# A change to a kernel

A Trainium2 kernel in raw Bass. Each change is traced through the code before it is run; then its result is given, and at the end why.

## The inputs

From the reference program:

~~~python
D_MODEL = 1024
BATCH = 1
SEQ = 1024
DEPTH = 1
DEC_BATCH = 1
DEC_SEQ = 1024
PAST_LEN = 128
HEAD_DIM = 64
HEADS_PER_GROUP = 4
ATTN_PATTERNS = ((128, 1), (512, 4), (2048, 16))
N_ATTN_HEADS = HEADS_PER_GROUP * len(ATTN_PATTERNS)
ATTN_WIDTH = N_ATTN_HEADS * HEAD_DIM
ATTN_OUT_WIDTH = HEADS_PER_GROUP * HEAD_DIM
ROPE_DIM = HEAD_DIM // 4
ROPE_THETA = 500000.0
POOL_WINDOWS = (2, 4, 8, 16)
POOL_WIDTH = D_MODEL // 2
POOL_GROUP = POOL_WIDTH // len(POOL_WINDOWS)
IN_WIDTH = POOL_WIDTH + 3 * ATTN_WIDTH
D_FF = -(-8 * D_MODEL // (3 * 256)) * 256
BLOCK_Q = 64
NORM_EPS = 1e-6
kernel_name = "gated_pool_dilated_attn_encoder"
_drawn_inputs = setup_inputs
def setup_inputs(seed: int = 0) -> dict:
    key = jax.random.key(seed)
    ks = jax.random.split(key, 18)
    f32 = jnp.float32
    def dense(k, shape, fan_in):
        return jax.random.normal(k, shape, f32) * (fan_in ** -0.5)
    def gain(k, shape):
        return 1.0 + 0.05 * jax.random.normal(k, shape, f32)
    return {
        "x_prompt": jax.random.normal(ks[0], (BATCH, SEQ, D_MODEL), f32),
        "x_sample": jax.random.normal(ks[1], (DEC_BATCH, DEC_SEQ, D_MODEL), f32),
        "norm_mix": gain(ks[2], (DEPTH, D_MODEL)),
        "w_in": dense(ks[3], (DEPTH, D_MODEL, IN_WIDTH), D_MODEL),
        "pool_maps": dense(ks[4], (DEPTH, len(POOL_WINDOWS), POOL_GROUP, POOL_GROUP), POOL_GROUP),
        "pool_scale": gain(ks[5], (DEPTH, POOL_WIDTH)),
        "w_up_pool": dense(ks[6], (DEPTH, POOL_WIDTH, D_MODEL), POOL_WIDTH),
        "w_up_attn": dense(ks[7], (DEPTH, ATTN_OUT_WIDTH, D_MODEL), ATTN_OUT_WIDTH),
        "w_gate": dense(ks[8], (DEPTH, D_MODEL, 2 * D_MODEL), D_MODEL),
        "b_gate": 0.02 * jax.random.normal(ks[9], (DEPTH, 2 * D_MODEL), f32),
        "w_out": dense(ks[10], (DEPTH, D_MODEL, D_MODEL), D_MODEL),
        "norm_ffn": gain(ks[11], (DEPTH, D_MODEL)),
        "w_ffn_gate": dense(ks[12], (DEPTH, D_MODEL, D_FF), D_MODEL),
        "w_ffn_up": dense(ks[13], (DEPTH, D_MODEL, D_FF), D_MODEL),
        "w_ffn_down": dense(ks[14], (DEPTH, D_FF, D_MODEL), D_FF),
        "norm_final": gain(ks[15], (D_MODEL,)),
    }
def setup_inputs(seed=0):
    import zlib
    import numpy as np
    out = dict(_drawn_inputs(seed))
    spreads = {}
    factors = {'b_gate': 8.0}
    for name, (base, spread) in spreads.items():
        noise = np.random.default_rng([zlib.crc32(name.encode()), seed]).standard_normal(out[name].shape)
        drawn = base * np.exp(spread * noise) if base else spread * noise
        out[name] = __import__('jax').numpy.asarray(drawn.astype(out[name].dtype))
    for name, factor in factors.items():
        out[name] = (out[name] * factor).astype(out[name].dtype)
    return out
~~~

## The kernel

This version passes the check below. Parts that the changes do not touch are left out, as marked.

~~~python
from contextlib import ExitStack
import numpy as np
import concourse.bass as bass
from concourse import mybir
F32 = mybir.dt.float32
F32R = mybir.dt.float32r
ALU = mybir.AluOpType
ACT = mybir.ActivationFunctionType
AX_X = mybir.AxisListType.X
P = 128
SEQS, T, D = 2, 1024, 1024
KD = D // P
TT = T // P
H2 = 512
HEAD, HPG, GROUPS = 64, 4, 3
# ... lines 16 to 21 left out
FF_TILES = FF // P
# ... lines 23 to 25 left out
UNITS = 2 * TT
# ... lines 27 to 34 left out
N_QK, N_VP = 6, GROUPS
# ... lines 36 to 39 left out
N_PAIRS = FF0 + FF_PAIRS
FRONT = 7 * FF0
N_PROD = 7 * N_PAIRS
KC = FF_TILES // 2
DOWN = (("A11", 0, True, ((0, 0),)), ("S1", 1, True, ((1, 1),)), ("S2", 0, False, ((0, 1),)),
# ... lines 45 to 52 left out
FINAL = (0, 2, 4, 6, 1, 3, 5, 7)
# ... lines 54 to 81 left out
N2_AFTER = {8 + v: [v - 1] for v in range(1, 8)}
N2_AFTER.update({17: [7, 8], 18: [9, 10], 19: [11, 12], 20: [13, 14]})
# ... lines 84 to 91 stand in the diff
    "s_full": N_UNITS, "s_read": N_UNITS, "negmax_ready": N_UNITS, "p_ready": N_UNITS, "pt_full": N_UNITS,
    "pt_ready": N_UNITS, "o_full": N_UNITS, "o_ready": N_UNITS,
# ... lines 94 to 97 left out
    "y_sum": TT, "yhi_ready": TT, "y_ready": TT, "wo_hi_ready": N_WO, "wo_ready": N_WO, "wo_used": 21,
    "out_full": OUT_ADDS, "x_added": OUT_ADDS + 32,
# ... lines 100 to 106 stand in the diff
                 "va_in0": 6, "va_in1": 6, "gst_stored0": 2 * N_SPILL, "gst_stored1": 2 * N_SPILL,
                 "rec_in0": 4, "rec_in1": 4, "wu_in0": 8, "wu_in1": 8, "gl_in0": 4, "gl_in1": 4,
                 "wo_in0": N_WO // 2, "wo_in1": N_WO // 2, "ff_stored0": 36, "ff_stored1": 30,
                 "a12_stored0": 6, "a12_stored1": 5})
DMA_SEMS.update({f"v_stored{g}": 4 for g in range(GROUPS)})
# ... lines 112 to 117 left out
def due(name, s, n):
    step = 16 if name in DMA_SEMS else 1
    return (s * PER_SEQ[name] + n) * step
# ... lines 121 to 135 left out
def chunks(g, b):
    lo, wid, tiles, _ = window(g, b)
    at = [v_tokens(g)[v] for v in tiles]
    assert min(at)[0] == lo and sum(n for _, n in at) == wid
    return [(first - lo, n) for first, n in at]
class Chain:
    def __init__(self, eng, sem):
        self.eng, self.sem, self.n = eng, sem, 0
    def link(self, ins):
        self.n += 1
        ins.then_inc(self.sem, 1)
        self.eng.wait_ge(self.sem, self.n)
def encoder(nc, x, w_in, maps, w_up_pool, w_up_attn, w_gate, w_out, w_fg, w_fu, w_fd,
# ... lines 149 to 151 left out
    with ctx:
        def sem(name):
            return ctx.enter_context(nc.semaphore(name))
        base = 16512
        def at(name, offset, shape, dt=F32):
            return nc.alloc_sbuf_tensor_at(name, [P] + shape, dt, offset=base + offset)
        SP_ = 28672
        S = at("S", 0, [4, 7, 2, 4, P], F32R)
        XR = 4 * SP_
        WR = XR + 32768
        WX = WR + 36864
        SR = WX + 20480
# ... lines 164 to 174 stand in the diff
        t_lo = [at(f"t_lo{r}", WR + 18432 + 4096 * r, [H2], F32R) for r in range(RING)]
# ... lines 176 to 183 stand in the diff
        V = [at(f"V_att{r}", XR + 16384 + 4608 * r, [9, P]) for r in range(2)]
        prob, probT = at("prob", XR + 25600, [2, 2, 256]), at("probT", XR + 29696, [4, P])
        gst = [at(f"gst{r}", WX + 2048 * r, [H2]) for r in range(2)]
        Uh, pw0, pw1 = (at(name, WX + 4096 + 2112 * n, [H2 + 16]) for n, name in enumerate(("Uh", "pw0", "pw1")))
        pool_hi, pool_lo = at("pool_hi", WX + 6208, [H2], F32R), at("pool_lo", WX + 8320, [H2], F32R)
# ... lines 189 to 206 left out
        wo_hi = [at(f"wo_hi{r}", o, [D], F32R) for r, o in enumerate(wo_at)]
        wo_lo = [at(f"wo_lo{r}", o + 4096, [D], F32R) for r, o in enumerate(wo_at)]
        xn2 = [at(f"xn2_{p}", WR + 16384 * (1 - p % 2), [2, D]) for p in range(4)]
        mixed2 = [[at(f"mixed2_{p}_{c}", o + 2048 * c, [4, P]) for c in range(4)]
                  for p, o in enumerate((S3_ + 4096, S2_, S3_ + 4096, WR + 8192))]
# ... lines 212 to 218 stand in the diff
        d_at = (WR + 8192, WR + 12288, WX + 8192, WX + 12288)
# ... lines 220 to 225 stand in the diff
            o = off[0]
            off[0] = o + (n + 31) // 32 * 32
# ... lines 228 to 235 stand in the diff
        ps = ctx.enter_context(nc.psum_tensor("ps", [P, 8, H2], F32))
# ... lines 237 to 249 stand in the diff
            [sems[f"{name}{r}"] for r in range(2)] for name in (
                "wraw_in", "qk_stored", "qa_in", "va_in", "gst_stored", "rec_in", "wu_in", "gl_in", "wo_in",
# ... lines 252 to 265 left out
        def half(h):
            return slice(h * H2, (h + 1) * H2)
        x_t = x.rearrange("s (t p) d -> s t p d", p=P)
        out_t = out.rearrange("s (t p) d -> s t p d", p=P)
        block = ctx.enter_context(nc.Block())
        @block.sync
        def _(sp):
# ... lines 273 to 278 left out
            def pair_columns(n):
# ... lines 280 to 291 left out
                return (w, P * i), (w, P * (i + KC))
            def load_pair(s, n):
                for j, (w, c) in enumerate(pair_columns(n)):
                    sp.dma_start(wraw_of(n)[:, :, j, :], w[:, :, c:c + P]).then_inc(wraw_in[n % 2], 16)
# ... lines 296 to 321 stand in the diff
                sp.dma_start(v_rows[g, half(h), P * j:P * j + P].rearrange("(b p) c -> p b c", p=P), vst[c][:, :, :]
                             ).then_inc(v_stored[g], 16)
            def store_spill(s, n, c):
# ... lines 325 to 328 left out
                    sp.wait_ge(sums_done, due("sums_done", s, 5 * n + 2 + c))
# ... lines 330 to 336 stand in the diff
            def load_v(s, p):
                g, c = p // 2, slice(P * (p % 2), P * (p % 2 + 1))
                dst, src = V[p % 2], v_rows[g][:, c]
                if p < 2:
                    sp.wait_ge(v_stored[0], due("v_stored0", s, 4))
                    sp.wait_ge(qk_ready, due("qk_ready", s, 24))
# ... lines 343 to 345 left out
                if g == 0:
                    sp.dma_start(dst[:, 0:7, :], src[RADIUS:T - RADIUS, :].rearrange("(j p) c -> p j c", p=P)
                                 ).then_inc(va_in[p % 2], 16)
                    sp.dma_start(dst[0:RADIUS, 7, :], src[0:RADIUS, :]).then_inc(va_in[p % 2], 16)
                    sp.dma_start(dst[0:RADIUS, 8, :], src[T - RADIUS:T, :]).then_inc(va_in[p % 2], 16)
# ... lines 351 to 362 left out
            def load_channels(s, e):
# ... lines 364 to 371 left out
                dst, src = (Uh[:, 8:8 + H2 + 8], slice(0, H2 + 8)) if h == 0 else (Uh[:, 0:8 + H2], slice(H2 - 8, T))
# ... lines 373 to 423 left out
            def load_rows(s, m):
# ... lines 425 to 429 left out
                sp.wait_ge(t_ready, due("t_ready", s, max(m - 3, N_PROD - 7)))
                if o == 0 and k == 0:
                    sp.wait_ge(prod_done, due("prod_done", s, N_PROD - 6))
                if o == 0 and k == 2:
                    sp.wait_ge(t_ready, due("t_ready", s, N_PROD - 1))
# ... lines 435 to 438 left out
                if o == 5:
                    sp.wait_ge(t_made, due("t_made", s, PAIR_SUMS + 2 * KC + k + 1))
                sp.dma_start(R[r][k][:, :], w_fd_r[c * KC + k][:, half(j)]).then_inc(r_in[q % 4], 16)
            def load_part(s, m):
                o, k = divmod(m - N_PROD, KC)
                r = (m - N_PROD) % 4
                if m >= N_PROD + 4:
# ... lines 446 to 452 stand in the diff
                        sp.wait_ge(t_ready, due("t_ready", s, 7 * n))
                        load_pair(s, n + 1)
# ... lines 455 to 470 left out
                    if m == 7 * SPILL0 + 2:
                        sp.wait_ge(vt_full, due("vt_full", s, 12))
                        sp.dma_start(maps_raw[:, :, :], maps.rearrange("g c d -> c g d")).then_inc(maps_in, 16)
# ... lines 474 to 513 left out
                for op in range(4, N_WO):
                    if op < 8:
                        for t in (2 * op - 8, 2 * op - 7):
                            sp.dma_start(X[:, t, :], x_t[s, t]).then_inc(xr_in, 16)
# ... lines 518 to 523 left out
                for i in range(steps - 1):
                    for n in (FF0 + 2 * i + 2, FF0 + 2 * i + 3):
                        sp.wait_ge(t_ready, due("t_ready", s, 7 * (n - 1)))
# ... lines 527 to 531 left out
                for m in range(N_PROD, N_OPS):
                    load_rows(s, m)
                    load_part(s, m)
                    if m == N_PROD + 3:
# ... lines 536 to 541 stand in the diff
                return ([a[:, c * H2:(c + 1) * H2].rearrange("p (k c) -> p k c", c=P) for a in xs for c in range(2)])
            def mix_first(s, w, p):
                s1, s2 = (mixed1, mixed2)[w][p][0][:, :, :], (mixed1, mixed2)[w][p][1][:, :, :]
                a11, a12, a21, a22 = parts_of([xb[p][0], xb[p][1]] if w == 0 else [xn2[p][:, 0, :], xn2[p][:, 1, :]])
                n = 16 * w + 4 * p
                pool.wait_ge(xn_ready, due("xn_ready", s, 8 * w + 2 * p + 2))
                if w == 0 and p == 2:
                    pool.wait_ge(tr_full, due("tr_full", s, 7))
                if w == 1 and p == 2:
                    pool.wait_ge(tr_full, due("tr_full", s, 35))
                nc.gpsimd.tensor_tensor(s1, a21, a22, ALU.add).then_inc(mix_made, 1)
                pool.wait_ge(mix_made, due("mix_made", s, n + 1))
                nc.gpsimd.tensor_tensor(s2, s1, a11, ALU.subtract).then_inc(mix_made, 1)
            def mix_last(s, w, p):
                s2, s3, s4 = ((mixed1, mixed2)[w][p][c][:, :, :] for c in range(1, 4))
                a11, a12, a21, a22 = parts_of([xb[p][0], xb[p][1]] if w == 0 else [xn2[p][:, 0, :], xn2[p][:, 1, :]])
                n = 16 * w + 4 * p
                nc.gpsimd.tensor_tensor(s3, a11, a21, ALU.subtract).then_inc(mix_made, 1)
                pool.wait_ge(mix_made, due("mix_made", s, n + 2))
                nc.gpsimd.tensor_tensor(s4, a12, s2, ALU.subtract).then_inc(mix_made, 1)
            def low_part(s, m, src):
                pool.wait_ge(thi_ready, due("thi_ready", s, m + 1))
                r = m % RING
                shape = (lambda a: a.rearrange("p (k c) -> p k c", c=P)) if len(src.shape) == 3 else (lambda a: a)
                nc.gpsimd.tensor_tensor(shape(t_lo[r][:, :]), src, shape(t_hi[r][:, :]).bitcast(F32), ALU.subtract
                                        ).then_inc(t_ready, 1)
# ... lines 568 to 611 left out
            def rows_sum(s, o, k):
# ... lines 613 to 616 left out
                if o == 1:
                    loaded(1)
                    pool.wait_ge(t_ready, due("t_ready", s, N_PROD + k + 1))
                    a, b, c = r1, r2, r1
                elif o == 2:
                    loaded(2)
                    pool.wait_ge(t_ready, due("t_ready", s, N_PROD + KC + k + 1))
                    a, b, c = r1, r3, r1
                elif o == 4:
                    pool.wait_ge(t_made, due("t_made", s, PAIR_SUMS + k + 1))
                    a, b, c = r2, r3, r2
                else:
                    pool.wait_ge(t_ready, due("t_ready", s, N_PROD + 2 * KC + k + 1))
                    a, b, c = r1, r3, r1
                nc.gpsimd.tensor_tensor(a, b, c, ALU.subtract).then_inc(t_made, 1)
# ... lines 632 to 638 left out
            def out_low(s, op):
                pool.wait_ge(wo_hi_ready, due("wo_hi_ready", s, op + 1))
                if op == 0:
                    pool.wait_ge(wu_ready, due("wu_ready", s, TT))
                r = SLOT_OF[op]
# ... lines 644 to 650 stand in the diff
                    mix_last(s, 0, p)
                for n in range(FF0):
# ... lines 653 to 677 left out
                for m in range(N_PROD, N_OPS):
                    o, k = divmod(m - N_PROD, KC)
                    o_next, k_next = divmod(m + 1 - N_PROD, KC)
                    if o_next in (1, 2, 4):
                        rows_sum(s, o_next, k_next)
# ... lines 683 to 688 stand in the diff
                    if m == N_PROD + 2:
                        third_sum(s, i)
                    if m == N_PROD + 3:
                        fourth_sum(s, i)
        @block.tensor
        def _(pe):
# ... lines 695 to 704 left out
            def part_transposes(s, w, fs):
                made = {"S1": 1, "S2": 2, "S3": 3, "S4": 4}
                for f in fs:
                    p, q = divmod(f, 7)
                    part = TR_ORDER[q]
                    b = TR_BANK[28 * w + f]
                    low, high = ((xb[p][0], xb[p][1]) if w == 0 else (xn2[p][:, 0, :], xn2[p][:, 1, :]))
                    m = (mixed1, mixed2)[w][p]
                    src = {"A11": low[:, 0:H2], "A12": low[:, H2:D], "A22": high[:, H2:D]}
                    pe.wait_ge(xn_ready, due("xn_ready", s, 8 * w + 2 * p + 2))
                    if part in made:
                        pe.wait_ge(mix_made, due("mix_made", s, 16 * w + 4 * p + made[part]))
                    bank_read(b)
                    for k in range(4):
                        tile = m[made[part] - 1][:, k, :] if part in made else src[part][:, k * P:(k + 1) * P]
                        ins = nc.tensor.transpose(ps[:, b, k * P:(k + 1) * P], tile, ident_sb[:, :])
                    ins.then_inc(tr_full, 1)
                    last[b] = ("s_ready", s, 28 * w + f + 1)
            def scores(s, unit):
                g, p, b = unit // UNITS, unit // TT, unit % TT
                lo, wid, _, _ = window(g, b)
# ... lines 726 to 864 left out
            def down_products(s, m):
                o, k = divmod(m - N_PROD, KC)
                part, group, begins, _ = DOWN[o]
                pe.wait_ge(t_ready, due("t_ready", s, m + 1))
                pe.wait_ge(d_ready, due("d_ready", s, m - N_PROD + 1))
                slot, d = m % RING, (m - N_PROD) % 4
                for t in range(4):
# ... lines 872 to 875 left out
                    ins = three(ps[:, b, :], y, (t_hi[slot][:, :], t_lo[slot][:, :]), begins and k == 0, k == KC - 1)
                    if t == 3:
                        ins.then_inc(prod_done, 1)
                    elif k == KC - 1:
                        ins.then_inc(down_full, 1)
# ... lines 881 to 887 stand in the diff
                        if m in VT_AFTER:
# ... lines 889 to 900 left out
                for t in OUT_ROUNDS[-1][0]:
                    for visit in range(len(VISITS) - 3, len(VISITS)):
                        out_products(s, visit, (t,))
                        part_transposes(s, 1, N2_LAST[t, visit])
                part_transposes(s, 1, range(N2_DONE, 28))
                for n in range(FF0, N_PAIRS):
                    for m in range(7 * n, 7 * n + 7):
                        pair_product(s, m)
# ... lines 909 to 914 stand in the diff
                             (edge_sb[:, :, :], edge)):
                act.dma_start(dst, src).then_inc(const_in, 16)
# ... lines 917 to 919 left out
            def stats(s, n, t, x_now, squares):
                nc.scalar.activation(squares[:, :], x_now, ACT.Square, accum_out=ss[:, t:t + 1]).then_inc(ss_ready, 1)
                act.wait_ge(ss_ready, due("ss_ready", s, n))
                nc.scalar.activation(std[:, t:t + 1], ss[:, t:t + 1], ACT.Sqrt,
                                     bias=eps[:, :], scale=1.0 / D).then_inc(std_ready, 1)
# ... lines 925 to 938 stand in the diff
            def operand_hi(s, m):
                r = m % RING
                if s or m >= RING:
                    act.wait_ge(prod_done, due("prod_done", s, max(m - RING + 1, 0)))
                dst = t_hi[r][:, :]
                if m >= N_PROD:
# ... lines 945 to 949 left out
                    else:
                        act.wait_ge(t_made, due("t_made", s, PAIR_SUMS + KC * (0, 0, 1, 1, 2, 0, 3)[o] + k + 1))
                else:
# ... lines 953 to 956 left out
                    if made:
                        act.wait_ge(t_made, due("t_made", s, 4 * n + made))
                    src = (w[:, 0:4, 0, :], t2[:, :, :], w[:, 4:8, 0, :], w[:, 0:4, 1, :], t1[:, :, :],
                           w[:, 4:8, 0, :], w[:, 4:8, 1, :])[o]
                    dst = blocks(dst)
                    if n == FF0 and o < RING:
                        act.wait_ge(tr_full, due("tr_full", s, 28 + N2_DONE))
                nc.scalar.copy(dst, src).then_inc(thi_ready, 1)
# ... lines 965 to 973 left out
            def first_result(s, n):
                act.wait_ge(prod_done, due("prod_done", s, 7 * n + 3))
                if n < SPILL0:
# ... lines 977 to 979 left out
                    dst = vT[0][:, :]
                else:
                    dst = gst[0][:, :]
# ... lines 983 to 992 left out
            def exp_unit(s, unit):
                wid = window(unit // UNITS, unit % TT)[1]
                act.wait_ge(negmax_ready, due("negmax_ready", s, unit + 1))
                for h in range(2):
                    ins = nc.scalar.activation(prob[:, unit % 2, h, 0:wid], masked[:, h, 0:wid], ACT.Exp,
                                               bias=o_st[:, unit % 4, 2 * HEAD + h:2 * HEAD + h + 1],
                                               scale=HEAD ** -0.5,
                                               accum_out=o_st[:, unit % 4, 2 * HEAD + 2 + h:2 * HEAD + 3 + h])
# ... lines 1001 to 1047 left out
            def sigmoid(s, j, a):
                r = j % 2
                act.wait_ge(gl_in[r], due(f"gl_in{r}", s, j // 2 + 1))
                nc.scalar.activation(gl[r][:, a, :], gl[r][:, a, :], ACT.Sigmoid,
                                     bias=b_g[:, 8 * a + j:8 * a + j + 1]).then_inc(sig_ready, 1)
# ... lines 1053 to 1073 left out
            def silu(s, n, c):
                h, j = RESULTS[c]
                i = (n - FF0) // 2
                if c == 0:
                    act.wait_ge(prod_done, due("prod_done", s, 7 * n + 3))
# ... lines 1079 to 1083 left out
                nc.scalar.activation(act_f[i % 2][:, j, h, :], ps[:, bank0(n) + c, :], ACT.Silu).then_inc(silu_done, 1)
# ... lines 1085 to 1092 left out
            def part_hi(s, m):
                d = m - N_PROD
                act.wait_ge(d_in[d % 4], due(f"d_in{d % 4}", s, d // 4 + 1))
                if d in (2, 3):
                    act.wait_ge(t_ready, due("t_ready", s, N_PROD))
                elif d > 3:
                    act.wait_ge(prod_done, due("prod_done", s, m - 3))
# ... lines 1100 to 1117 stand in the diff
                operand_hi(s, 2)
                for m in range(FRONT):
                    n, o = divmod(m, 7)
# ... lines 1121 to 1138 left out
                    if m == 7 * SPILL0 + 3:
                        round_maps(s)
# ... lines 1141 to 1146 stand in the diff
                        merge_scale(s, (m - MERGE0) // 6, [(m - MERGE0) % 2])
                    if m == MERGE0 + 4:
# ... lines 1149 to 1158 left out
                for j in range(TT):
# ... lines 1160 to 1168 left out
                    if j == 4:
                        act.dma_start(gain2[:, :], norm_ffn.partition_broadcast(P)).then_inc(gffn_in, 16)
# ... lines 1171 to 1199 left out
                for m in range(N_PROD, N_OPS):
                    o, k = divmod(m - N_PROD, KC)
                    if m + 4 < N_OPS:
                        part_hi(s, m + 4)
                        operand_hi(s, m + 4)
# ... lines 1205 to 1219 stand in the diff
            chain = Chain(dve, dve_chain)
            V_ = nc.vector
            def blocks(a):
                return a.rearrange("p (k c) -> p k c", c=P)
            def normed(s, n, t, out, src, gain, ready):
                dve.wait_ge(std_ready, due("std_ready", s, n))
# ... lines 1226 to 1235 stand in the diff
                if t == 4:
# ... lines 1237 to 1243 stand in the diff
                    n, part = 28 * w + f, PARTS.index(TR_ORDER[q])
                    dve.wait_ge(shi_ready, due("shi_ready", s, n + 1))
                    V_.tensor_tensor(S[:, p, part, 1, :, :], blocks(ps[:, TR_BANK[n], :]),
                                     S[:, p, part, 0, :, :].bitcast(F32), ALU.subtract).then_inc(s_ready, 1)
# ... lines 1248 to 1262 left out
            def after_product(s, m):
# ... lines 1264 to 1270 left out
                dve.wait_ge(prod_done, due("prod_done", s, m + 1))
# ... lines 1272 to 1284 left out
            def rope_job(s, n, c):
# ... lines 1286 to 1289 left out
                else:
                    dve.wait_ge(prod_done, due("prod_done", s, 7 * n + 3))
                if job:
                    dve.wait_ge(qk_ready, due("qk_ready", s, job))
# ... lines 1294 to 1308 stand in the diff
                _, wid, _, m = window(unit // UNITS, unit % TT)
                dve.wait_ge(s_full, due("s_full", s, unit + 1))
                if unit == 0:
                    dve.wait_ge(v_stored[GROUPS - 1], due(f"v_stored{GROUPS - 1}", s, 4))
                    dve.wait_ge(mask_in, due("mask_in", s, 2))
# ... lines 1314 to 1324 left out
            def window_sums(s, e):
                g, h = POOL_JOBS[e]
                dve.wait_ge(uh_in, due("uh_in", s, e + 1))
# ... lines 1328 to 1348 left out
            def merge_differences(s, batch):
# ... lines 1350 to 1354 left out
                for g in range(GROUPS):
                    ins = V_.tensor_tensor(heads(d3[:, g, :]), heads(mn[:, :]), neg[g], ALU.subtract)
                ins.then_inc(diff_ready, 1)
            def merge_coefficients(s, batch):
# ... lines 1359 to 1361 left out
                for g in range(GROUPS):
                    ins = V_.tensor_tensor(heads(wden[:, g, :]), heads(e3[:, g, :]), dens[g], ALU.mult)
# ... lines 1364 to 1422 left out
            def times(s, n, c):
# ... lines 1424 to 1428 left out
                else:
                    dve.wait_ge(prod_done, due("prod_done", s, 7 * n + 3))
                a = act_f[i % 2][:, j, h, :]
                V_.tensor_tensor(a, a, ps[:, bank0(n) + c, :], ALU.mult).then_inc(ff_done, 1)
            def part_low(s, m):
                d = m - N_PROD
                dve.wait_ge(dhi_ready, due("dhi_ready", s, d + 1))
                V_.tensor_tensor(d_lo[d % 4][:, :], d_raw[d % 4][:, :], d_hi[d % 4][:, :].bitcast(F32), ALU.subtract
                                 ).then_inc(d_ready, 1)
            def add_quarter(s, o, which):
                _, group, _, quarters = DOWN[o]
                h, n = quarters[which]
                for t in range(4):
                    if t == 3:
                        dve.wait_ge(prod_done, due("prod_done", s, N_PROD + KC * (o + 1)))
# ... lines 1444 to 1447 left out
                    xs = X[:, 2 * t + h, half(n)]
# ... lines 1449 to 1466 stand in the diff
                    n, o = divmod(m - 1, 7)
# ... lines 1468 to 1473 stand in the diff
                    if stage == 0:
# ... lines 1475 to 1528 left out
                for m in range(N_PROD, N_OPS):
# ... lines 1530 to 1534 left out
                    if m + 4 < N_OPS:
# ... lines 1536 to 1546 stand in the diff
    cos, sin = np.cos(ang.astype(np.float64)).T, np.sin(ang.astype(np.float64)).T
    rope = np.zeros((P, 2, T), np.float32)
    rope[:, 0] = 1.0
# ... lines 1550 to 1563 left out
    return rope, masks.astype(np.float32), diag.astype(np.float32), np.eye(P, dtype=np.float32), edge
# ... lines 1565 to 1567 left out
def kernel(**inputs):
# ... lines 1569 to 1579 left out
    consts = [nc.inline_tensor(c, n).ap() for c, n in zip(constants(), ("rope", "masks", "diag", "ident", "edge"))]
    scratch = nc.dram_tensor("records", (2 * GROUPS, T, REC), F32, kind="Internal").ap()
    qk_rows = nc.dram_tensor("qk_rows", (N_QK, P, 2, T), F32, kind="Internal").ap()
    v_rows = nc.dram_tensor("v_rows", (GROUPS, T, HPG * HEAD), F32, kind="Internal").ap()
# ... lines 1584 to 1591 left out
~~~

## The check

Each version is built for the chip and then run in the instruction-level simulator with its race detector on. The run must end, and the outputs must be finite and agree with the reference within bounds. A version can fail by a data race, a semaphore race, a deadlock, NaN or inf, wrong values, a read of memory that it has not written, or a refusal by the build. The simulator fills memory that was never written with NaN and refuses most reads of bytes that still belong to an earlier tile. The race detector takes semaphore waits and drains, with what follows from them, as order. Queue order serves between TensorE's matmuls and transposes, except in the row-tile case below; on another engine it does not order a compute instruction's write after an earlier compute instruction's read, whatever the distance. It also counts as data races, when nothing orders them, two engines on one PSUM bank and 32-partition quadrant, reads included; two matmuls from different row tiles of one tiling mode into one bank and quadrant; and two Pool instructions in which different Q7 cores both read or both write the same 16 partitions, the cores being counted from each operand's start partition. A wait on an engine's compute instruction covers its earlier compute instructions. Most reads of SBUF or PSUM bytes last written under another tensor's name are refused, padding included.

## Change 1, to the kernel above

~~~diff
--- before.py
+++ after.py
@@ -84,8 +84,10 @@
 N2_LAST = {(t, 21 + v): [15 + 3 * n + v] for n, t in enumerate(OUT_ROUNDS[-1][0]) for v in range(3)}
 N2_DONE = 21
 TR_BANK = [4 + f % 4 for f in range(28)] + [6 + f % 2 for f in range(7)] + [4 + f % 4 for f in range(21)]
+EARLY = {1: (0, 1, 2), 2: (3, 4), 3: (5, 6), 4: (7, 8), 5: (9, 10), 6: (11, 12), 7: (13,), 9: (14, 15), 10: (16,)}
+EARLY_DONE = 17
 PER_SEQ = {
-    "ss_ready": 24, "std_ready": 24, "xn_ready": 16, "mix_made": 32, "tr_full": 56, "shi_ready": 56, "s_ready": 56,
+    "ssx_ready": 8, "stdx_ready": 8, "ss_ready": 16, "std_ready": 16, "xn_ready": 16, "mix_made": 32, "tr_full": 56, "shi_ready": 56, "s_ready": 56,
     "t_made": PAIR_SUMS + 4 * KC, "thi_ready": N_OPS, "t_ready": N_OPS, "prod_done": N_OPS,
     "p1_copied": N_PAIRS, "sums_done": 5 * N_PAIRS,
     "rope_read": 24, "qk_ready": 24, "c11_copied": N_VP + N_SPILL, "vt_full": 12, "vst_ready": 12,
@@ -100,7 +102,7 @@
     "silu_done": 2 * FF_PAIRS, "ff_done": 2 * FF_PAIRS, "ff_mixed": 2 * FF_PAIRS,
     "dhi_ready": 7 * KC, "d_ready": 7 * KC, "down_full": 21, "fin_ready": TT,
 }
-DMA_SEMS = {"tab_in": 1, "mask_in": 2, "gmix_in": 1, "gffn_in": 1, "gfin_in": 1, "out_stored": TT, "maps_in": 1,
+DMA_SEMS = {"tab_in": 2, "godd_in": 1, "mask_in": 2, "gmix_in": 1, "gffn_in": 1, "gfin_in": 1, "even_stored": 4, "odd_stored": 4, "maps_in": 1,
             "uh_in": 8, "mix_stored": 8, "xr_in": TT}
 DMA_SEMS.update({f"x_in{p}": 2 for p in range(4)})
 DMA_SEMS.update({"wraw_in0": 42, "wraw_in1": 40, "qk_stored0": 6, "qk_stored1": 6, "qa_in0": 3, "qa_in1": 3,
@@ -164,11 +166,11 @@
         X = at("X", XR, [TT, D])
         S2_, S3_ = 2 * SP_, 3 * SP_
         xb = [[at(f"xb{p}_{e}", o + (4096 if p < 3 else 8192) * e, [D]) for e in range(2)]
-              for p, o in enumerate((S3_, S3_ + 8192, S3_, XR))]
+              for p, o in enumerate((S2_ + 4096, S2_ + 12288, S3_, XR))]
         mixed1 = [[at(f"mixed1_{p}_{c}", o, [4, P]) for c, o in enumerate(os)] for p, os in enumerate((
-            [S3_ + 16384 + 2048 * c for c in range(4)], [S2_ + 4096 + 2048 * c for c in range(4)],
-            [S3_ + 16384 + 2048 * c for c in range(4)], [XR + 16384, XR + 18432, XR + 24576, XR + 26624]))]
-        gain1, squares1 = at("gain1", S3_ + 24576, [D]), at("squares1", S2_, [D])
+            [S3_ + 8192 + 2048 * c for c in range(4)], [S2_ + 20480 + 2048 * c for c in range(4)],
+            [S3_ + 8192 + 2048 * c for c in range(4)], [XR + 16384, XR + 18432, XR + 24576, XR + 26624]))]
+        gain1, squares1 = at("gain1", S3_ + 24576, [D]), at("squares1", S3_ + 20480, [D])
         wraw_front = [at(f"wraw{r}", WR + 8192 * r, [8, 2, P]) for r in range(2)]
         wraw_ff = [at(f"wraw_ff{r}", o, [8, 2, P]) for r, o in enumerate((WX + 8192, WX))]
         t_hi = [at(f"t_hi{r}", WR + 16384 + 4096 * r, [H2], F32R) for r in range(RING)]
@@ -176,8 +178,9 @@
         t_front = [at("t1", WR + 32768, [4, P]), at("t2", WR + 34816, [4, P])]
         t_ff = [at("t1_ff", WX + 16384, [4, P]), at("t2_ff", WX + 18432, [4, P])]
         u2, v1 = [at(f"u2_{r}", SR + 2048 * r, [H2]) for r in range(2)], at("v1", SR + 4096, [H2])
-        qkst = [at(f"qkst{r}", XR + 8192 * r, [2, T]) for r in range(2)]
-        rope_sb, r_s = at("rope_sb", XR + 16384, [2, T]), at("rope_t", XR + 25600, [H2])
+        qkst = [[at(f"qkst{r}_{j}", XR + o, [T]) for j, o in enumerate(os)]
+                for r, os in enumerate(((16384, 24576), (4096, 12288)))]
+        rope_cos, rope_sin, r_s = at("rope_cos", XR, [T]), at("rope_sin", XR + 8192, [T]), at("rope_t", WX + 12288, [H2])
         vT = [at(f"vT{c}", WX + 4096 + 2048 * c, [H2]) for c in range(4)]
         vst = [at(f"vst{c}", WX + o, [4, P]) for c, o in enumerate((0, 2048, 12288, 14336))]
         qk = [at(f"qk_att{r}", XR + 8192 * r, [2, T]) for r in range(2)]
@@ -212,7 +215,7 @@
         gain2, squares2 = at("gain2", SR, [D]), at("squares2", S3_, [D])
         act_f = [at(f"act_f{r}", WR + 8192 * r, [2, 2, H2]) for r in range(2)]
         comb = [at(f"comb{c}", WR + 32768 + 2048 * c, [H2]) for c in range(2)]
-        r_at = [[0, 2048, WX + 16384, WX + 18432, SR, SR + 2048, SR + 4096] + [WR + 2048 * n for n in range(4)],
+        r_at = [[S2_, S2_ + 2048, WX + 16384, WX + 18432, SR, SR + 2048, SR + 4096] + [WR + 2048 * n for n in range(4)],
                 [4096 + 2048 * k for k in range(KC)], [4096 + 22528 + 2048 * k for k in range(KC)]]
         R = [[at(f"R{r}_{k}", o, [H2]) for k, o in enumerate(r_at[r])] for r in range(3)]
         d_raw = [at(f"d_raw{r}", WX + 2048 * r, [H2]) for r in range(4)]
@@ -220,6 +223,7 @@
         d_hi = [at(f"d_hi{r}", o, [H2], F32R) for r, o in enumerate(d_at)]
         d_lo = [at(f"d_lo{r}", o + 2048, [H2], F32R) for r, o in enumerate(d_at)]
         g_fin, squares3 = at("g_fin", WR + 32768, [D]), at("squares3", S3_ + 16384, [D])
+        g_odd, squares4 = at("g_odd", WX + 4096, [D]), at("squares4", WX, [D])
         off = [SR + 6144]
         def small(name, shape):
             n = int(np.prod(shape)) * 4
@@ -228,8 +232,9 @@
             return at(name, o, shape)
         ident_sb = small("ident_sb", [P])
         p_scale, b_g, edge_sb = small("p_scale", [4]), small("b_g", [16]), small("edge_sb", [4, 16])
-        zero, eps = small("zero", [1]), small("eps", [1])
+        eps = small("eps", [1])
         ss, std, rstd, mx = small("ss", [TT]), small("std", [TT]), small("rstd", [TT]), small("mx", [2])
+        ssx, stdx, rstdx = small("ssx", [TT]), small("stdx", [TT]), small("rstdx", [TT])
         mn, den, rden = (small(name, [16]) for name in ("mn", "den", "rden"))
         d3, e3, wden = (small(name, [3, 16]) for name in ("d3", "e3", "wden"))
         assert base + off[0] <= nc.sbuf_usable_end
@@ -237,13 +242,13 @@
         eps_set, const_in, dve_chain, maps_hi_ready, mixed_maps = (
             sem(n) for n in ("eps_set", "const_in", "dve_chain", "maps_hi_ready", "mixed_maps"))
         sems = {name: sem(name) for name in PER_SEQ}
-        (ss_ready, std_ready, xn_ready, mix_made, tr_full, shi_ready, s_ready, t_made, thi_ready, t_ready, prod_done,
+        (ssx_ready, stdx_ready, ss_ready, std_ready, xn_ready, mix_made, tr_full, shi_ready, s_ready, t_made, thi_ready, t_ready, prod_done,
          p1_copied, sums_done, rope_read, qk_ready, vt_full, vst_ready, s_full, s_read,
          negmax_ready, p_ready, pt_full, pt_ready, o_full, o_ready, pooled_ready, pool_hi_ready, pool_ready, mix_full,
          mix_read, mix_hi_ready, mixed_ready, diff_ready, weight_ready, coef_ready, scaled, merged, mt_full, mhi_ready,
          mT_ready, wu_hi_ready, wu_ready, up_full, sig_ready, a_read, b_read, y_sum, yhi_ready, y_ready, wo_hi_ready,
          wo_ready, wo_used, out_full, x_added, silu_done, ff_done, ff_mixed, dhi_ready, d_ready, down_full, fin_ready,
-         tab_in, mask_in, gmix_in, gffn_in, gfin_in, out_stored, maps_in, uh_in, mix_stored, xr_in) = (
+         tab_in, godd_in, mask_in, gmix_in, gffn_in, gfin_in, even_stored, odd_stored, maps_in, uh_in, mix_stored, xr_in) = (
             sems[name] for name in PER_SEQ if not name[-1].isdigit() and name != "c11_copied")
         c11_copied = sems["c11_copied"]
         (wraw_in, qk_stored, qa_in, va_in, gst_stored, rec_in, wu_in, gl_in, wo_in, ff_stored, a12_stored) = (
@@ -296,26 +301,32 @@
             def load_tokens(s, p):
                 for e in range(2):
                     sp.dma_start(xb[p][e][:, :], x_t[s, p + 4 * e]).then_inc(x_in[p], 16)
-            def first_norm(s):
-                if s:
-                    sp.wait_ge(prod_done, due("prod_done", s, 0))
+            def first_tokens(s):
                 load_tokens(s, 0)
                 sp.dma_start(gain1[:, :], norm_mix.partition_broadcast(P)).then_inc(gmix_in, 16)
                 load_tokens(s, 1)
-                load_pair(s, 0)
-                sp.wait_ge(tr_full, due("tr_full", s, 7))
+                if s == 0:
+                    load_pair(s, 0)
                 load_tokens(s, 2)
+            def last_tokens(s):
                 if s:
-                    sp.wait_ge(out_stored, due("out_stored", s, 0))
+                    sp.wait_ge(even_stored, due("even_stored", s, 0))
                 load_tokens(s, 3)
+                if s:
+                    sp.wait_ge(t_ready, due("t_ready", s, 0))
+                    load_pair(s, 0)
+                    sp.wait_ge(d_ready, due("d_ready", s, 0))
+                    sp.dma_start(g_odd[:, :], norm_final.partition_broadcast(P)).then_inc(godd_in, 16)
+                    sp.wait_ge(prod_done, due("prod_done", s, 0))
                 load_pair(s, 1)
                 sp.wait_ge(tr_full, due("tr_full", s, 28))
-                sp.dma_start(rope_sb[:, :, :], rope).then_inc(tab_in, 16)
+                for dst, n in ((rope_cos, 0), (rope_sin, 1)):
+                    sp.dma_start(dst[:, :], rope[:, n, :]).then_inc(tab_in, 16)
                 for dst, src in ((masks_sb[:, :, :], masks), (diag_sb[:, :], diag)):
                     sp.dma_start(dst, src).then_inc(mask_in, 16)
             def store_qk(s, p, j):
                 sp.wait_ge(qk_ready, due("qk_ready", s, 4 * p + 3 + j))
-                sp.dma_start(qk_rows[p, :, j, :], qkst[p % 2][:, j, :]).then_inc(qk_stored[p % 2], 16)
+                sp.dma_start(qk_rows[p, :, j, :], qkst[p % 2][j][:, :]).then_inc(qk_stored[p % 2], 16)
             def store_v(s, g, c):
                 h, j = RESULTS[c]
                 sp.wait_ge(vst_ready, due("vst_ready", s, 4 * g + c + 1))
@@ -330,7 +341,9 @@
                 sp.dma_start(sp_rows[2 * (n - SPILL0) + j][:, half(h)], gst[c % 2][:, :]).then_inc(gst_stored[c % 2], 16)
             def load_qk(s, p):
                 if p < 2:
-                    sp.wait_ge(qk_stored[p], due(f"qk_stored{p}", s, 6))
+                    sp.wait_ge(qk_ready, due("qk_ready", s, 24))
+                    for r in range(2):
+                        sp.wait_ge(qk_stored[r], due(f"qk_stored{r}", s, 6))
                 else:
                     sp.wait_ge(s_full, due("s_full", s, 8 * (p - 1)))
                 sp.dma_start(qk[p % 2][:, :, :], qk_rows[p]).then_inc(qa_in[p % 2], 16)
@@ -446,7 +459,9 @@
                     sp.wait_ge(d_ready, due("d_ready", s, m - N_PROD - 3))
                 sp.dma_start(d_raw[r][:, :], d_rows[PARTS.index(DOWN[o][0]), k]).then_inc(d_in[r], 16)
             for s in range(SEQS):
-                first_norm(s)
+                if s == 0:
+                    first_tokens(s)
+                last_tokens(s)
                 for m in range(FRONT):
                     n, o = divmod(m, 7)
                     if o == 0 and 1 <= n < FF0 - 1:
@@ -536,6 +551,9 @@
                         store_products(s, steps - 1)
                     if m == N_PROD + 4:
                         store_sums(s, steps - 1)
+                    if m == N_PROD + 3 * KC and s + 1 < SEQS:
+                        sp.wait_ge(prod_done, due("prod_done", s, N_PROD))
+                        first_tokens(s + 1)
         @block.gpsimd
         def _(pool):
             def parts_of(xs):
@@ -644,7 +662,7 @@
                 nc.gpsimd.tensor_tensor(wo_lo[r][:, :], wo_raw[op % 2][:, :], wo_hi[r][:, :].bitcast(F32), ALU.subtract
                                         ).then_inc(wo_ready, 1)
             for s in range(SEQS):
-                for p in range(4):
+                for p in range(3 if s else 0, 4):
                     mix_first(s, 0, p)
                     if p == 3:
                         low_part(s, 0, wraw_of(0)[:, 0:4, 0, :])
@@ -683,6 +701,10 @@
                     low_part(s, m, rows_of(o, k))
                     if o == 5:
                         rows_sum(s, 5, k)
+                    if o == 6 and s + 1 < SEQS and k in (1, 5, 9):
+                        mix_first(s + 1, 0, k // 4)
+                    if o == 6 and s + 1 < SEQS and k in (3, 7, 10):
+                        mix_last(s + 1, 0, k // 4 if k < 10 else 2)
                     i = FF_PAIRS // 2 - 1
                     if m == N_PROD + 1:
                         first_sums(s, i)
@@ -881,7 +903,7 @@
                     if k == KC - 1:
                         last[b] = ("x_added", s, ADDED_BY[o + 1] - 4 + t + 1)
             for s in range(SEQS):
-                part_transposes(s, 0, range(28))
+                part_transposes(s, 0, range(EARLY_DONE if s else 0, 28))
                 for n in range(FF0):
                     for m in range(7 * n, 7 * n + 7):
                         pair_product(s, m)
@@ -909,6 +931,9 @@
                     pair_banks(s, n)
                 for m in range(N_PROD, N_OPS):
                     down_products(s, m)
+                    o, k = divmod(m - N_PROD, KC)
+                    if o == 6 and s + 1 < SEQS:
+                        part_transposes(s + 1, 0, EARLY.get(k, ()))
         @block.scalar
         def _(act):
             for dst, src in ((ident_sb[:, :], ident), (p_scale[:, :], pool_scale), (b_g[:, :], b_gate),
@@ -925,14 +950,22 @@
             def first_stats(s, p):
                 act.wait_ge(x_in[p], due(f"x_in{p}", s, 2))
                 for e in range(2):
-                    stats(s, 2 * p + e + 1, 2 * p + e, xb[p][e][:, :], squares1)
+                    t = slice(2 * p + e, 2 * p + e + 1)
+                    nc.scalar.activation(squares1[:, :], xb[p][e][:, :], ACT.Square, accum_out=ssx[:, t]
+                                         ).then_inc(ssx_ready, 1)
+                    act.wait_ge(ssx_ready, due("ssx_ready", s, 2 * p + e + 1))
+                    nc.scalar.activation(stdx[:, t], ssx[:, t], ACT.Sqrt, bias=eps[:, :], scale=1.0 / D
+                                         ).then_inc(stdx_ready, 1)
             def second_stats(s, t):
                 act.wait_ge(x_added, due("x_added", s, 2 * t + 2))
-                stats(s, TT + t + 1, t, X[:, t, :], squares2)
+                stats(s, t + 1, t, X[:, t, :], squares2)
             def part_his(s, w, fs):
                 for f in fs:
                     p, q = divmod(f, 7)
                     n = 28 * w + f
+                    if s and n == 0:
+                        act.wait_ge(t_made, due("t_made", s, 0))
+                        act.wait_ge(t_ready, due("t_ready", s - 1, N_PROD + 6 * KC))
                     act.wait_ge(tr_full, due("tr_full", s, n + 1))
                     nc.scalar.copy(S[:, p, PARTS.index(TR_ORDER[q]), 0, :, :], blocks(ps[:, TR_BANK[n], :])
                                    ).then_inc(shi_ready, 1)
@@ -1100,18 +1133,19 @@
                 nc.scalar.copy(d_hi[d % 4][:, :], d_raw[d % 4][:, :]).then_inc(dhi_ready, 1)
             def final_stats(s, n):
                 act.wait_ge(x_added, due("x_added", s, ADDED_BY[6] if n < 4 else ADDED_BY[6] + n - 3))
-                stats(s, 2 * TT + n + 1, FINAL[n], X[:, FINAL[n], :], squares3)
+                stats(s, TT + n + 1, FINAL[n], X[:, FINAL[n], :], squares3 if n < 4 else squares4)
             def store_out(s, n):
                 act.wait_ge(fin_ready, due("fin_ready", s, n + 1))
-                act.dma_start(out_t[s, FINAL[n]], X[:, FINAL[n], :]).then_inc(out_stored, 16)
+                act.dma_start(out_t[s, FINAL[n]], X[:, FINAL[n], :]).then_inc((even_stored, odd_stored)[n // 4], 16)
             for s in range(SEQS):
-                first_stats(s, 0)
-                first_stats(s, 1)
-                part_his(s, 0, range(7))
-                first_stats(s, 2)
-                part_his(s, 0, range(7, 14))
-                first_stats(s, 3)
-                part_his(s, 0, range(14, 21))
+                if s == 0:
+                    first_stats(s, 0)
+                    first_stats(s, 1)
+                    part_his(s, 0, range(7))
+                    first_stats(s, 2)
+                    part_his(s, 0, range(7, 14))
+                    first_stats(s, 3)
+                    part_his(s, 0, range(14, 21))
                 operand_hi(s, 0)
                 part_his(s, 0, range(21, 28))
                 operand_hi(s, 1)
@@ -1141,6 +1175,10 @@
                     e, stage = pool_step(m)
                     if stage == 2:
                         round_pooled(s, e)
+                    if s and m < 4:
+                        final_stats(s - 1, 4 + m)
+                    if s and 2 <= m < 6:
+                        store_out(s - 1, 2 + m)
                     if m in (MERGE0, MERGE0 + 6):
                         merge_weights(s, (m - MERGE0) // 6)
                     if m in (MERGE0 + 2, MERGE0 + 3, MERGE0 + 8, MERGE0 + 9):
@@ -1205,15 +1243,27 @@
                     if o == 2 and k == 0:
                         act.wait_ge(ff_stored[0], due("ff_stored0", s, 36))
                         act.dma_start(g_fin[:, :], norm_final.partition_broadcast(P)).then_inc(gfin_in, 16)
-                    if o == 6 and 2 <= k < 6:
-                        final_stats(s, k - 2)
-                    if o == 6 and 6 <= k < 10:
-                        store_out(s, k - 6)
-                for n in range(4, TT):
-                    final_stats(s, n)
-                for n in range(4, TT):
-                    store_out(s, n)
-            act.wait_ge(out_stored, due("out_stored", SEQS, 0))
+                    if o == 5 and s + 1 < SEQS and k in (1, 3):
+                        first_stats(s + 1, k // 2)
+                    if o == 6 and k == 1 and s + 1 < SEQS:
+                        first_stats(s + 1, 2)
+                    if o == 6 and s + 1 < SEQS:
+                        part_his(s + 1, 0, EARLY.get(k - 1, ()))
+                    if o == 6 and k in (2, 3, 6, 7):
+                        final_stats(s, (2, 3, 6, 7).index(k))
+                    if o == 6 and k in (5, 6, 9, 10):
+                        store_out(s, (5, 6, 9, 10).index(k))
+                if s + 1 < SEQS:
+                    part_his(s + 1, 0, range(EARLY_DONE - 1, 18))
+                    first_stats(s + 1, 3)
+                    part_his(s + 1, 0, range(18, 21))
+                else:
+                    for n in range(4, TT):
+                        final_stats(s, n)
+                    for n in range(4, TT):
+                        store_out(s, n)
+            act.wait_ge(even_stored, due("even_stored", SEQS, 0))
+            act.wait_ge(odd_stored, due("odd_stored", SEQS, 0))
         @block.vector
         def _(dve):
             nc.vector.memset(eps[:, :], EPS).then_inc(eps_set, 1)
@@ -1226,10 +1276,14 @@
                 chain.link(V_.reciprocal(rstd[:, t:t + 1], std[:, t:t + 1]))
                 V_.scalar_tensor_tensor(out=out, in0=src, scalar=rstd[:, t:t + 1], in1=gain[:, :],
                                         op0=ALU.mult, op1=ALU.mult).then_inc(ready, 1)
-            def first_norm(s, p):
-                for e in range(2):
-                    t = 2 * p + e
-                    normed(s, t + 1, t, xb[p][e][:, :], xb[p][e][:, :], gain1, xn_ready)
+            def first_norm(s, t):
+                if t == 0:
+                    dve.wait_ge(gmix_in, due("gmix_in", s, 1))
+                x = xb[t // 2][t % 2][:, :]
+                dve.wait_ge(stdx_ready, due("stdx_ready", s, t + 1))
+                chain.link(V_.reciprocal(rstdx[:, t:t + 1], stdx[:, t:t + 1]))
+                V_.scalar_tensor_tensor(out=x, in0=x, scalar=rstdx[:, t:t + 1], in1=gain1[:, :],
+                                        op0=ALU.mult, op1=ALU.mult).then_inc(xn_ready, 1)
             def second_norm(s, t):
                 if t == 0:
                     dve.wait_ge(gffn_in, due("gffn_in", s, 1))
@@ -1237,7 +1291,7 @@
                     dve.wait_ge(tr_full, due("tr_full", s, 35))
                 if t == 6:
                     dve.wait_ge(tr_full, due("tr_full", s, 42))
-                normed(s, TT + t + 1, t, xn2[t // 2][:, t % 2, :], X[:, t, :], gain2, xn_ready)
+                normed(s, t + 1, t, xn2[t // 2][:, t % 2, :], X[:, t, :], gain2, xn_ready)
             def part_los(s, w, fs):
                 for f in fs:
                     p, q = divmod(f, 7)
@@ -1294,15 +1348,17 @@
                 else:
                     dve.wait_ge(s_ready, due("s_ready", s, 28))
                 r_c, r_sh = ps[:, 4, :], ps[:, 5, :]
-                V_.tensor_tensor(r_c, ps[:, c, :], rope_sb[:, 0, half(h)], ALU.mult)
+                V_.tensor_tensor(r_c, ps[:, c, :], rope_cos[:, half(h)], ALU.mult)
                 V_.stream_shuffle(r_sh, ps[:, c, :], partner).then_inc(rope_read, 1)
                 dve.wait_ge(rope_read, due("rope_read", s, job + 1))
-                chain.link(V_.tensor_tensor(r_s[:, :], r_sh, rope_sb[:, 1, half(h)], ALU.mult))
+                chain.link(V_.tensor_tensor(r_s[:, :], r_sh, rope_sin[:, half(h)], ALU.mult))
+                if s and n == 1 and c == 0:
+                    dve.wait_ge(odd_stored, due("odd_stored", s, 0))
                 if n > 1:
                     dve.wait_ge(qk_stored[n % 2], due(f"qk_stored{n % 2}", s, 2 * (n // 2)))
                 d = DIL[n // 2]
                 w = H2 // d
-                V_.tensor_tensor(qkst[n % 2][:, j, :].rearrange("p (r i) -> p r i", r=d)[:, :, h * w:(h + 1) * w],
+                V_.tensor_tensor(qkst[n % 2][j][:, :].rearrange("p (r i) -> p r i", r=d)[:, :, h * w:(h + 1) * w],
                                  r_c.rearrange("p (i r) -> p r i", r=d), r_s[:, :].rearrange("p (i r) -> p r i", r=d),
                                  ALU.add).then_inc(qk_ready, 1)
             def softmax_unit(s, unit):
@@ -1449,18 +1505,22 @@
                     V_.tensor_tensor(xs, xs, ps[:, 4 * group + t, :], ALU.add).then_inc(x_added, 1)
             def final_norm(s, n):
                 t = FINAL[n]
-                normed(s, 2 * TT + n + 1, t, X[:, t, :], X[:, t, :], g_fin, fin_ready)
+                if n == 4 and s + 1 < SEQS:
+                    dve.wait_ge(godd_in, due("godd_in", s, 1))
+                normed(s, TT + n + 1, t, X[:, t, :], X[:, t, :], g_fin if n < 4 or s + 1 == SEQS else g_odd, fin_ready)
             for s in range(SEQS):
-                dve.wait_ge(gmix_in, due("gmix_in", s, 1))
-                first_norm(s, 0)
-                first_norm(s, 1)
-                part_los(s, 0, range(7))
-                first_norm(s, 2)
-                part_los(s, 0, range(7, 14))
-                first_norm(s, 3)
-                part_los(s, 0, range(14, 28))
+                if s == 0:
+                    for t in range(4):
+                        first_norm(s, t)
+                    part_los(s, 0, range(7))
+                    for t in (4, 5):
+                        first_norm(s, t)
+                    part_los(s, 0, range(7, 14))
+                    for t in (6, 7):
+                        first_norm(s, t)
+                    part_los(s, 0, range(14, 28))
                 dve.wait_ge(const_in, 16 * 4)
-                dve.wait_ge(tab_in, due("tab_in", s, 1))
+                dve.wait_ge(tab_in, due("tab_in", s, 2))
                 for m in range(FRONT + 1):
                     if m:
                         after_product(s, m - 1)
@@ -1468,6 +1528,8 @@
                     if m and n < N_QK and o in (2, 4, 5, 6):
                         rope_job(s, n, (2, 4, 5, 6).index(o))
                     unit = m - ATT0
+                    if s and 1 <= m < 5:
+                        final_norm(s - 1, 3 + m)
                     if 0 <= unit < N_UNITS:
                         softmax_unit(s, unit)
                     e, stage = pool_step(m)
@@ -1536,11 +1598,23 @@
                         part_low(s, m + 4)
                     if o == 6 and k == 2:
                         dve.wait_ge(gfin_in, due("gfin_in", s, 1))
-                    if o == 6 and 3 <= k < 7:
-                        final_norm(s, k - 3)
+                    if o == 5 and s + 1 < SEQS and 3 <= k < 7:
+                        first_norm(s + 1, k - 3)
+                    if o == 6 and s + 1 < SEQS and k in (3, 4):
+                        first_norm(s + 1, k + 1)
+                    if o == 6 and k in (3, 4, 7, 8):
+                        final_norm(s, (3, 4, 7, 8).index(k))
+                    if o == 6 and s + 1 < SEQS:
+                        part_los(s + 1, 0, EARLY.get(k - 1, ()))
                 add_quarter(s, 6, 0)
-                for n in range(4, TT):
-                    final_norm(s, n)
+                if s + 1 < SEQS:
+                    part_los(s + 1, 0, range(EARLY_DONE - 1, 18))
+                    for t in (6, 7):
+                        first_norm(s + 1, t)
+                    part_los(s + 1, 0, range(18, 28))
+                else:
+                    for n in range(4, TT):
+                        final_norm(s, n)
 def constants():
     inv = (THETA ** (-np.arange(ROPE_HALF, dtype=np.float32) / ROPE_HALF)).astype(np.float32)
     ang = np.arange(T, dtype=np.float32)[:, None] * inv[None, :]
~~~

### Trace

1. Hunks in order.
- EARLY, EARLY_DONE; ssx/stdx semaphores, ss/std cut to 16.
- tab_in 2, godd_in, out_stored split into even/odd.
- xb0, xb1 move into S2_, xb2 stays at S3_; mixed1 (p = 0 to 2), squares1 move.
- qkst, rope tables and r_s move; R[0][0:2] goes from 0 to S2_.
- g_odd, squares4 added; zero replaced by ssx, stdx, rstdx.
- SP: first_tokens, last_tokens, store_qk, load_qk. Pool, PE, ACT and DVE: next sequence's first norm inside o == 6; odd final norms inside the next front.

2. Space. SR = 204800, so small buffers start at 16512 + 210944 = 227456. They take ident 512, p_scale 32, b_g 64, edge 256, eps 32, ss/std/rstd/mx 128, the three new ones 96, mn/den/rden 192, d3/e3/wden 576: 1888 bytes, ending at 229344. trn2 has 229376 per partition. 32 bytes remain if `sbuf_usable_end` is that size, so the assert holds. `zero` has no printed use.

3. Semaphore tuples. Dictionary order is ssx, stdx, ss, std...; tab_in, godd_in, mask_in..., even_stored, odd_stored, maps_in. Both unpackings match. godd_in is loaded once, in s = 1; the wait is due(0, 1) = 16, which matches. tab_in gets two DMAs and waits due(s, 2). even_stored due(1, 0) = 64 after four stores.

4. Do the new tokens collide with live S bytes? FF_TILES is 22, KC 11. R[1] covers 4096 to 26624, R[2] 26624 to 49152; xb0, xb1 and mixed1_1 cover 61440 to 86016; R[0][0:2] covers 57344 to 61440; xb2, mixed1_0, squares3, squares1 and gain1 tile S3_ at 0, 8192, 16384, 20480, 24576. Nothing overlaps except mixed1_0 with mixed1_2, and mix_first(p = 2) waits `tr_full` 7. Loading waits `prod_done` N_PROD, so all pair products have read S. Closed.

5. Early writes into S[0] and S[1] land on R[1], R[2]. ACT waits at n == 0 for `t_made` due(s, 0), covering all row sums through o = 5, and `t_ready` N_PROD + 6*KC, which follows Pool's reads and, through thi_ready, ACT's own. The o = 6 rows come from r1, by rows_sum(5) writing r1. R[0][0:2] now sits in S[2] part 0, first endangered by f = 14 at k = 9. Its tr_full follows PE products 0 and 1, which waited t_ready. Closed. xb0 and xb1 under S[2] are read by transposes 0 to 13, earlier on PE; Pool's reads precede the mix_made those transposes waited on.

6. Deadlock by hand, RING = 4 (t_hi starts at WR + 16384, step 4096, t1 at 32768). ACT trip k of o = 6 needs product k, up to k = 6. PE k = 1 does f 0, 1, 2; mix_last(0) sits in Pool k = 3, whose thi came from ACT trip o = 5, k = 10. PE k = 2 does f 4 in bank 4, needing s_ready of f 0: DVE trip 2, after ACT trip 2, after product 2, which is issued first. PE k = 4 does f 7, 8: mix_last(1) is in Pool k = 7, thi from ACT trip 3. PE k = 4's f 8 needs f 4 from DVE trip 3, whose final_norm(0) needs ACT trip 2. Closed. PE k = 9 does f 14, 15 with xn 6 from DVE 4 (stdx 6 from ACT 1), PE k = 10 does f 16 after mix_first(2) in Pool k = 9 (thi from ACT 5), and mix_last(2) in Pool k = 10 has its thi from ACT 6. No cycle.

7. Do banks 4 to 7 clash with o = 6 output? The o = 6 group and the trips that add o = 5 are left out. bank_read orders reuse; the opening rows alternate groups 0, 1, 0, and ACT already waits for the o = 5 adds at k = 2. If those adds stood as late as DVE trip 3, PE k = 1 would be stuck behind them. The printed lines do not settle this.

8. Tail of s = 0. ACT handles f 16, 17, first_stats(3), f 18 to 20; DVE does the same order after add_quarter; PE restarts at 17. xb3 and mixed1_3 lie on X tiles 0, 2, 4, 6; SP waits even_stored before the load and every later access follows x_in3. load_pair(1, 0) into WR waits all t_ready, so R[0][7:11] has been read; load_pair(1) waits prod_done, so d_hi has been read.

9. Odd tiles remain live into s = 1. rope_cos and rope_sin cover tiles 0 and 2, qkst[0] tiles 4 and 6, qkst[1] tiles 1 and 3. The first qkst[1] write, n = 1, waits odd_stored 64. Final norms run at DVE m = 1..4, stores at ACT m = 2..5, rope n = 1 at m = 10, since divmod(m - 1, 7) gives o = 2 there. ACT m = 5 needs fin 8 from DVE m = 4, which needs product 3, whose operand is already made. Closed. Where masks_sb and diag_sb lie is left out; a place inside tile 5 or 7 would be overwritten before the odd stores. That cannot be settled.

10. g_odd (WX + 4096) waits all d_ready; squares4 (WX) follows operand_hi's `prod_done` due(s, 0), after every d_lo read. At the end of s = 1, x_added follows the last products. vT and vst write there only from n = 6, long after m = 4 through product order. r_s at WX + 12288 equals vst[2]: vst follows V products, after the rope banks are released.

11. Attention reuse. load_qk now waits qk_ready 24 and both stores, so rope and qkst[1] are finished. prob at XR + 25600 overlaps qkst0_1, yet ACT writes it after scores, after load_qk. load_v overlaps qkst[0] and prints only v_stored and qk_ready; the order against load_qk on SP is left out. The store of qkst[0] is a DMA read; after load_qk it is covered by SP's own wait.

12. Weighing. Every printed hazard is closed by a named wait. The riskiest new access is ACT's early write of S[0] over R[1], closed by the `t_made` and `t_ready` waits. The hidden places are the mask buffers, load_v's order and the o = 5 adds. The forecast is a pass, with a race as the main alternative.

Verdict before the run: it passes the check (chance of passing: 74 in 100).

### Result

The version passed the check. It also gave the right result on a Trainium2 chip.

## Why change 1 passed

A near version deadlocked:

~~~text
DeadlockException: Deadlock detected!
simulate(): machine quiescent with 30 timeline(s) still parked — deadlock:
  core 0 I-12398: parked on SemWait { wait: SyncWait { sync_type: semaphore, id: 119, ant_name: Some("sums_done"), wait_mode: sem_ge_imm, wait_value: Some(207), wait_reg: None }, receive_overhead_ns: 29 }
  core 0 I-1242: parked on SemWait { wait: SyncWait { sync_type: semaphore, id: 121, ant_name: Some("qk_ready"), wait_mode: sem_ge_imm, wait_value: Some(27), wait_reg: None }, receive_overhead_ns: 0 }
[cut]
~~~

From that version to this one:

~~~diff
--- before.py
+++ after.py
@@ -1507,5 +1507,5 @@
                 t = FINAL[n]
                 if n == 4 and s + 1 < SEQS:
-                    dve.wait_ge(godd_in, due("godd_in", s + 1, 1))
+                    dve.wait_ge(godd_in, due("godd_in", s, 1))
                 normed(s, TT + n + 1, t, X[:, t, :], X[:, t, :], g_fin if n < 4 or s + 1 == SEQS else g_odd, fin_ready)
             for s in range(SEQS):
~~~

The easiest place to break is the gain for the four odd tiles of the first sequence, whose final norms now run inside the second sequence's front. `final_norm(s - 1, 3 + m)` passes 0 for the sequence, so `dve.wait_ge(godd_in, due("godd_in", s, 1))` asks for (0 * 1 + 1) * 16 = 16. The only printed load of `g_odd` stands under `if s:` in `last_tokens`, so it runs once and brings `godd_in` to exactly 16. Before that load the printed waits of SP in `last_tokens` are the first sequence's four even stores (`even_stored`), its `t_ready` and its `d_ready`, none of which needs this norm, so the wait closes no cycle.

The near version asked for `due("godd_in", s + 1, 1)`, which is 32. No second load exists, so Vector stops at m = 1 of the second sequence. The message fits: `qk_ready` 27 is 24 + 3, the first `store_qk` of that sequence. `sums_done` 207 is 5 * 41 + 2, likely the second sum of its pair 0, with 41 pairs from the 42 + 40 raw loads. `qk_ready` is raised by Vector's later work, in `rope_job`; the line that raises `sums_done` is not printed. The printed part cuts the `godd_in` wait itself, but that line is the only difference. The rule, from the code, is that a wait may not exceed what all increments add up to.

The trace in hindsight. No step that bears on the verdict is found false. Step 1 is loose in placing the next sequence's first norm inside o == 6: `first_stats` for p = 0 and 1 and `first_norm` for t = 0 to 3 run at o == 5, and the last pair runs after the loop, as step 8 says. Step 3 decided the case: it counted one load of `godd_in` and a wait of 16, the very line in which the near version differs. It did not spell out that 32 would stop Vector, and step 12 gave the riskiest place to the early write of S[0], which also holds.

The pass settles, for the checker, the doubts that rested on left-out lines: the place of the o = 5 adds in step 7, the mask buffers in step 9, and the order of `load_v` against `load_qk` in step 11. The right result on the chip is a separate run, and agrees.

To carry over. When work of one sequence moves into the loop of the next, recompute each semaphore target with the sequence index the call really passes, and compare it with the total that all increments can reach.
